# Slot budgets, the z-gate buffer and the weight-chunk order in the attention/LRU hybrid layer

A Trainium2 kernel in Tile, reviewed for correctness before it was run.

## The reference

~~~python
import math
import jax, jax.numpy as jnp
from jax import lax
import numpy as np
D_MODEL = 1024
BATCH = 1
SEQ = 512
DEPTH = 1
D_MIX = D_MODEL
D_ATTN = D_MIX // 2
D_LRU = D_MIX - D_ATTN
HEAD_DIM = 64
N_ATTN_HEADS = D_ATTN // HEAD_DIM
N_LRU_BLOCKS = 8
LRU_BLOCK = D_LRU // N_LRU_BLOCKS
CONV_WIDTH = 4
RG_C = 8.0
MOBA_BLOCK = 256
MOBA_TOPK = 3
Q_CHUNK = 32
D_IN = 4 * D_ATTN + 2 * D_LRU
EPS = 1e-6
kernel_name = "hybrid_moba_rglru_adaln"
def rmsnorm(x, w):
    xf = x.astype(jnp.float32)
    y = xf * lax.rsqrt(jnp.mean(xf * xf, axis=-1, keepdims=True) + EPS)
    return (y * w.astype(jnp.float32)).astype(x.dtype)
def alibi_slopes(n_heads):
    return jnp.exp2(-8.0 * (jnp.arange(n_heads, dtype=jnp.float32) + 1.0) / n_heads)
def moba_attention(q, k, v):
    B, S, H, Dh = q.shape
    n_blk = -(-S // MOBA_BLOCK)
    s_pad = n_blk * MOBA_BLOCK
    k_eff = min(MOBA_TOPK, n_blk)
    pad = ((0, 0), (0, s_pad - S), (0, 0), (0, 0))
    q = jnp.transpose(q, (0, 2, 1, 3))
    k = jnp.transpose(jnp.pad(k, pad), (0, 2, 1, 3))
    v = jnp.transpose(jnp.pad(v, pad), (0, 2, 1, 3))
    k_blocks = k.reshape(B, H, n_blk, MOBA_BLOCK, Dh)
    v_blocks = v.reshape(B, H, n_blk, MOBA_BLOCK, Dh)
    k_mean = jnp.mean(k_blocks.astype(jnp.float32), axis=3)
    scale = Dh ** -0.5
    slopes = alibi_slopes(H)[None, :, None, None]
    blk_ids = jnp.arange(n_blk)
    offs = jnp.arange(MOBA_BLOCK)
    b_ix = jnp.arange(B)[:, None, None, None]
    h_ix = jnp.arange(H)[None, :, None, None]
    n_sel = k_eff * MOBA_BLOCK
    def chunk(ci):
        q0 = ci * Q_CHUNK
        qb = q0 // MOBA_BLOCK
        qc = lax.dynamic_slice_in_dim(q, q0, Q_CHUNK, axis=2).astype(jnp.float32)
        q_pos = q0 + jnp.arange(Q_CHUNK)
        gate = jnp.einsum('bhqd,bhnd->bhqn', qc, k_mean)
        gate = jnp.where(blk_ids < qb, gate, -jnp.inf)
        _, sel = lax.top_k(gate, k_eff)
        valid = sel < qb
        ks = k_blocks[b_ix, h_ix, sel].astype(jnp.float32)
        vs = v_blocks[b_ix, h_ix, sel].astype(jnp.float32)
        k_pos_sel = sel[..., None] * MOBA_BLOCK + offs
        dist_sel = (q_pos[None, None, :, None, None] - k_pos_sel).astype(jnp.float32)
        s_sel = jnp.einsum('bhqd,bhqkpd->bhqkp', qc, ks) * scale - slopes[..., None] * dist_sel
        s_sel = jnp.where(valid[..., None], s_sel, -jnp.inf).reshape(B, H, Q_CHUNK, n_sel)
        k_own = lax.dynamic_slice_in_dim(k, qb * MOBA_BLOCK, MOBA_BLOCK, axis=2).astype(jnp.float32)
        v_own = lax.dynamic_slice_in_dim(v, qb * MOBA_BLOCK, MOBA_BLOCK, axis=2).astype(jnp.float32)
        k_pos_own = qb * MOBA_BLOCK + offs
        dist_own = q_pos[:, None] - k_pos_own[None, :]
        s_own = jnp.einsum('bhqd,bhpd->bhqp', qc, k_own) * scale - slopes * dist_own.astype(jnp.float32)
        s_own = jnp.where(dist_own >= 0, s_own, -jnp.inf)
        p = jax.nn.softmax(jnp.concatenate([s_sel, s_own], axis=-1), axis=-1)
        p_sel = p[..., :n_sel].reshape(B, H, Q_CHUNK, k_eff, MOBA_BLOCK)
        p_own = p[..., n_sel:]
        out = (jnp.einsum('bhqkp,bhqkpd->bhqd', p_sel, vs)
               + jnp.einsum('bhqp,bhpd->bhqd', p_own, v_own))
        return out.astype(q.dtype)
    outs = lax.map(chunk, jnp.arange(S // Q_CHUNK))
    return jnp.transpose(outs, (1, 0, 3, 2, 4)).reshape(B, S, H * Dh)
def rg_lru(xl, conv_w, conv_b, a_w, a_b, x_w, x_b, lam):
    B, S, C = xl.shape
    xc = lax.conv_general_dilated(
        xl, conv_w[:, None, :].astype(xl.dtype), window_strides=(1,),
        padding=[(CONV_WIDTH - 1, 0)], dimension_numbers=('NWC', 'WIO', 'NWC'),
        feature_group_count=C) + conv_b
    xg = xc.reshape(B, S, N_LRU_BLOCKS, LRU_BLOCK)
    r = jax.nn.sigmoid(jnp.einsum('bsgi,gij->bsgj', xg, a_w).reshape(B, S, C) + a_b)
    i = jax.nn.sigmoid(jnp.einsum('bsgi,gij->bsgj', xg, x_w).reshape(B, S, C) + x_b)
    log_a = -RG_C * r.astype(jnp.float32) * jax.nn.softplus(-lam.astype(jnp.float32))
    a = jnp.exp(log_a)
    b = jnp.sqrt(-jnp.expm1(2.0 * log_a)) * (i * xc).astype(jnp.float32)
    def combine(left, right):
        a_l, b_l = left
        a_r, b_r = right
        return a_l * a_r, a_r * b_l + b_r
    _, h = lax.associative_scan(combine, (a, b), axis=1)
    return h.astype(xl.dtype)
def hybrid_layer(x, c, norm_w, ada_w, ada_b, w_in, conv_w, conv_b, rg_a_w, rg_a_b,
                 rg_x_w, rg_x_b, rg_lambda, attn_out_norm_w, lru_out_norm_w, w_out):
    B, S, _ = x.shape
    mod = jax.nn.silu(c) @ ada_w + ada_b
    shift, scale, gate = jnp.split(mod[:, None, :], 3, axis=-1)
    h = rmsnorm(x, norm_w) * (1.0 + scale) + shift
    proj = h @ w_in
    q, k, v, z_attn, x_lru, z_lru = jnp.split(
        proj, [D_ATTN, 2 * D_ATTN, 3 * D_ATTN, 4 * D_ATTN, 4 * D_ATTN + D_LRU], axis=-1)
    hs = (B, S, N_ATTN_HEADS, HEAD_DIM)
    y_attn = moba_attention(q.reshape(hs), k.reshape(hs), v.reshape(hs))
    y_attn = rmsnorm(y_attn, attn_out_norm_w) * jax.nn.silu(z_attn)
    y_lru = rg_lru(x_lru, conv_w, conv_b, rg_a_w, rg_a_b, rg_x_w, rg_x_b, rg_lambda)
    y_lru = rmsnorm(y_lru, lru_out_norm_w) * jax.nn.silu(z_lru)
    y = jnp.concatenate([y_attn, y_lru], axis=-1) @ w_out
    return x + gate * y
def setup_inputs(seed: int = 0) -> dict:
    key = jax.random.key(seed)
    ks = jax.random.split(key, 20)
    f32 = jnp.float32
    L = DEPTH
    nrm = lambda k, shape, s: jax.random.normal(k, shape, f32) * s
    u = jax.random.uniform(ks[13], (L, D_LRU), f32, 0.9, 0.999)
    a0 = u ** (1.0 / RG_C)
    return {
        "x": jax.random.normal(ks[0], (BATCH, SEQ, D_MODEL), f32),
        "c": jax.random.normal(ks[1], (BATCH, D_MODEL), f32),
        "norm_w": 1.0 + nrm(ks[2], (L, D_MODEL), 0.05),
        "ada_w": nrm(ks[3], (L, D_MODEL, 3 * D_MODEL), D_MODEL ** -0.5),
        "ada_b": nrm(ks[4], (L, 3 * D_MODEL), 0.01),
        "w_in": nrm(ks[5], (L, D_MODEL, D_IN), D_MODEL ** -0.5),
        "conv_w": nrm(ks[6], (L, CONV_WIDTH, D_LRU), CONV_WIDTH ** -0.5),
        "conv_b": nrm(ks[7], (L, D_LRU), 0.01),
        "rg_a_w": nrm(ks[8], (L, N_LRU_BLOCKS, LRU_BLOCK, LRU_BLOCK), LRU_BLOCK ** -0.5),
        "rg_a_b": nrm(ks[9], (L, D_LRU), 0.01),
        "rg_x_w": nrm(ks[10], (L, N_LRU_BLOCKS, LRU_BLOCK, LRU_BLOCK), LRU_BLOCK ** -0.5),
        "rg_x_b": nrm(ks[11], (L, D_LRU), 0.01),
        "rg_lambda": jnp.log(a0) - jnp.log1p(-a0),
        "attn_out_norm_w": 1.0 + nrm(ks[14], (L, D_ATTN), 0.05),
        "lru_out_norm_w": 1.0 + nrm(ks[15], (L, D_LRU), 0.05),
        "w_out": nrm(ks[16], (L, D_MIX, D_MODEL), D_MIX ** -0.5),
        "final_norm_w": 1.0 + nrm(ks[17], (D_MODEL,), 0.05),
    }
def reference(x, c, norm_w, ada_w, ada_b, w_in, conv_w, conv_b, rg_a_w, rg_a_b, rg_x_w,
              rg_x_b, rg_lambda, attn_out_norm_w, lru_out_norm_w, w_out, final_norm_w):
    for l in range(DEPTH):
        x = hybrid_layer(x, c, norm_w[l], ada_w[l], ada_b[l], w_in[l], conv_w[l], conv_b[l],
                         rg_a_w[l], rg_a_b[l], rg_x_w[l], rg_x_b[l], rg_lambda[l],
                         attn_out_norm_w[l], lru_out_norm_w[l], w_out[l])
    return rmsnorm(x, final_norm_w)
_drawn_inputs = setup_inputs
def setup_inputs(seed=0):
    import zlib
    import numpy as np
    out = dict(_drawn_inputs(seed))
    spreads = {}
    factors = {'ada_b': 4.631,
     'conv_b': 8.0,
     'rg_a_b': 59.939,
     'rg_x_b': 23.333,
     'attn_out_norm_w': 3.379,
     'lru_out_norm_w': 3.894}
    for name, (base, spread) in spreads.items():
        noise = np.random.default_rng([zlib.crc32(name.encode()), seed]).standard_normal(out[name].shape)
        drawn = base * np.exp(spread * noise) if base else spread * noise
        out[name] = __import__('jax').numpy.asarray(drawn.astype(out[name].dtype))
    for name, factor in factors.items():
        out[name] = (out[name] * factor).astype(out[name].dtype)
    return out
~~~

## The kernel before

This version deadlocked:

~~~text
DeadlockException: Deadlock detected!
Tile p8_170_962 (needed by I-1199, InstTensorTensor from kernel.py::63) is waiting for a slot of tag 'p8' of pool 'sb' (bufs=5); all of that tag's slots are held by p8_112_665, p8_168_959, p8_169_961, p8_182_1040, p8_183_1041.
Tile wh_231_1249 (needed by I-1251, InstActivation from kernel.py::50) is waiting for a slot of tag 'wh' of pool 'sb' (bufs=3); all of that tag's slots are held by wh_216_1164, wh_222_1203, wh_228_1243.
Tile raw_239_1265 (needed by I-1266, InstDMACopy from kernel.py::190) is waiting for a slot of tag 'raw' of pool 'sb' (bufs=3); all of that tag's slots are held by raw_230_1247, raw_233_1253, raw_236_1259.
If the tiles on a line above must be live at the same time, raise bufs= for their tag or give some of them another tag.
  line 504, in kernel: with tile.TileContext(nc) as tc:
~~~

~~~python
from contextlib import ExitStack
import numpy as np
import concourse.bass as bass
import concourse.tile as tile
from concourse import mybir
from concourse._compat import with_exitstack
from concourse.masks import make_identity
F32 = mybir.dt.float32
F32R = mybir.dt.float32r
AF = mybir.ActivationFunctionType
OP = mybir.AluOpType
AX = mybir.AxisListType
P = 128
S = 512
D = 1024
KT = D // P
NT = S // P
HD = 64
EPS = 1e-6
NEG = -3e38
FIRST = [8, 9, 10, 11, 0, 4, 16]
REST = [17, 18, 19, 1, 5, 12, 20, 21, 22, 23, 2, 6, 13, 3, 7, 14, 15]
_V = [("c", 8), ("nw", 8), ("bsh", 8), ("bsc", 8), ("cw", 16), ("cb", 4), ("ba", 4), ("bx", 4),
      ("lam", 4), ("wa", 4), ("wl", 4)]
VOFF, NV = {}, 0
for _n, _w in _V:
    VOFF[_n] = (NV, NV + _w)
    NV += _w
@with_exitstack
def hybrid_kernel(ctx, tc, x, vecs, ada_ss, ada_g, bgate, w1, wt, gw, w_out, fnw, out):
    nc = tc.nc
    V, A, G, T = nc.vector, nc.scalar, nc.gpsimd, nc.tensor
    nosync = mybir.DependencyInfo(mybir.DependencyClass.NoSync, mybir.DependencyReason.DATA)
    cp = ctx.enter_context(tc.tile_pool(name="cp", bufs=1))
    sb = ctx.enter_context(tc.tile_pool(name="sb", bufs=2))
    pp = ctx.enter_context(tc.tile_pool(name="pp", bufs=2, space=bass.MemoryType.PSUM))
    BUFS = {"raw": 3, "wh": 3, "wl": 3, "ada": 4, "h": 8, "qk": 6, "p0": 2, "p1": 2, "p2": 2, "p3": 2, "p8": 5, "tmp": 4,
            "t0h": 2, "t0l": 2, "t1h": 2, "t1l": 2, "t2h": 2, "t2l": 2, "t3": 2}
    cnt = [0]
    def st(shape, tag, dt=F32):
        cnt[0] += 1
        return sb.tile(shape, dt, tag=tag, bufs=BUFS[tag], name=f"{tag}_{cnt[0]}")
    def ps(tag, shape=(P, S)):
        cnt[0] += 1
        return pp.tile(list(shape), F32, tag=tag, bufs=2, name=f"ps_{tag}_{cnt[0]}")
    def const(shape, name, dt=F32):
        return cp.tile(shape, dt, tag=name, name=name)
    runs = {"set": None, "now": [], "before": []}
    def act(o, i, f, group=None, **kw):
        ins = A.activation(o, i, f, **kw)
        if group is not None:
            if runs["set"] != group:
                if runs["now"]:
                    runs["before"] = runs["now"]
                runs["set"], runs["now"] = group, []
            for b in runs["before"]:
                tc.add_manual_dep(ins.ins, b.ins.name, nosync, reason="activation table")
            runs["now"].append(ins)
        return ins
    def f32(ap):
        return ap.bitcast(F32)
    def sub_lo(eng, o, full, hi):
        eng.tensor_tensor(o, full, f32(hi), op=OP.subtract)
    vec = const([P, NV], "vec")
    nc.sync.dma_start(vec, vecs)
    def vc(name, i=None, n=1):
        a, b = VOFF[name]
        return vec[:, a:b] if i is None else vec[:, a + i:a + i + n]
    ident = const([P, P], "ident")
    make_identity(nc, ident)
    ones = const([P, P], "ones")
    G.memset(ones, 1.0)
    eps = const([P, 1], "eps")
    G.memset(eps, EPS)
    mhalf = const([P, NT], "mhalf")
    G.memset(mhalf, -0.5)
    DW = 640
    dist = const([P, DW], "dist")
    G.iota(dist, pattern=[[8, DW]], base=-8 * 384, channel_multiplier=-8, allow_small_or_imprecise_dtypes=True)
    G.affine_select(dist, dist, pattern=[[-1, DW]], base=384, channel_multiplier=1,
                    compare_op=OP.is_ge, fill=NEG)
    lam = vc("lam")
    sp = const([P, 8, 4], "sp")
    ab, m, e, d2, s1, s2, pol, csp = (sp[:, i] for i in range(8))
    V.scalar_tensor_tensor(ab, lam, -1.0, lam, op0=OP.mult, op1=OP.max)
    act(e, ab, AF.Exp, "exp", scale=-1.0)
    V.tensor_scalar(m, lam, -1.0, 0.0, op0=OP.mult, op1=OP.max)
    V.tensor_scalar(d2, e, 2.0, None, op0=OP.add)
    V.reciprocal(d2, d2)
    V.tensor_tensor(s1, e, d2, op=OP.mult)
    V.tensor_tensor(s2, s1, s1, op=OP.mult)
    V.tensor_scalar(pol, s2, 2.0 / 15, 2.0 / 13, op0=OP.mult, op1=OP.add)
    for n in (11, 9, 7, 5, 3, 1):
        V.tensor_tensor(pol, pol, s2, op=OP.mult)
        V.tensor_scalar(pol, pol, 2.0 / n, None, op0=OP.add)
    V.tensor_tensor(pol, pol, s1, op=OP.mult)
    V.tensor_tensor(csp, m, pol, op=OP.add)
    V.tensor_scalar(csp, csp, 8.0, None, op0=OP.mult)
    nsp = const([P, 2, 4], "nsp")
    V.tensor_scalar(nsp[:, 0], csp, -1.0, None, op0=OP.mult)
    V.tensor_scalar(nsp[:, 1], csp, -2.0, None, op0=OP.mult)
    sc = const([P, KT], "sc")
    act(sc, vc("c"), AF.Sigmoid, "sigmoid")
    V.tensor_tensor(sc, sc, vc("c"), op=OP.mult)
    nwb = const([P, KT], "nwb")
    V.scalar_tensor_tensor(nwb, vc("bsc"), 1.0, vc("nw"), op0=OP.add, op1=OP.mult)
    whalf = const([P, 2, 4], "whalf")
    V.tensor_scalar(whalf[:, 0], vc("wa"), 0.5, None, op0=OP.mult)
    V.tensor_scalar(whalf[:, 1], vc("wl"), 0.5, None, op0=OP.mult)
    ada_t = {}
    def load_ada(j):
        ada_t[j] = []
        for h in range(2):
            t = st([P, 4, 2 * P], "ada")
            nc.sync.dma_start(t, ada_ss[j, h])
            ada_t[j].append(t)
    w1raw = {}
    def load_w1(k):
        w1raw[k] = st([P, 7 * P], "raw")
        nc.sync.dma_start(w1raw[k], w1[k])
    load_ada(0)
    xs = []
    for t in range(NT):
        xt = st([P, D], "qk")
        nc.sync.dma_start(xt, x[t * P:(t + 1) * P])
        xs.append(xt)
    load_w1(0)
    load_ada(1)
    load_w1(1)
    xT = [st([P, 4, S], "p8") for _ in range(2)]
    ss = const([P, NT], "ss")
    for t in range(NT):
        junk = st([P, D], "wl")
        act(junk, xs[t], AF.Square, accum_out=ss[:, t:t + 1])
        act(ss[:, t:t + 1], ss[:, t:t + 1], AF.Sqrt, "sqrt", scale=1.0 / D, bias=eps)
        V.reciprocal(ss[:, t:t + 1], ss[:, t:t + 1])
        V.tensor_scalar(xs[t], xs[t], ss[:, t:t + 1], None, op0=OP.mult)
        for h in range(2):
            b = ps(("acc", "pv", "s", "pt")[t], (P, 4, P))
            for i in range(4):
                T.transpose(b[:, i], xs[t][:, (4 * h + i) * P:(4 * h + i + 1) * P], ident)
            dst = xT[h][:, :, t * P:(t + 1) * P]
            if h == 0:
                act(dst, b, AF.Copy)
            else:
                V.tensor_copy(dst, b)
    hh, hl = {}, {}
    hiT = [st([P, 2, S], "h", F32R) for _ in range(4)]
    loT = [st([P, 2, S], "h", F32R) for _ in range(4)]
    AB = const([P, KT, 2], "AB")
    pv4 = [ps("acc"), ps("acc"), ps("pv"), ps("pv")]
    pq0, pk0, pxl0 = ps("s"), ps("s"), ps("pt")
    for j in range(KT):
        if 1 <= j < KT - 1:
            load_ada(j + 1)
            load_w1(j + 1)
        acc = st([P, 2 * P], "tmp")
        for k in range(KT):
            src = ada_t[j][k // 4][:, k % 4]
            if k == 0:
                V.tensor_scalar(acc, src, sc[:, k:k + 1], None, op0=OP.mult)
            else:
                V.scalar_tensor_tensor(acc, src, sc[:, k:k + 1], acc, op0=OP.mult, op1=OP.add)
        pa = ps("pt", (P, 2, P))
        for i in range(2):
            T.transpose(pa[:, i], acc[:, i * P:(i + 1) * P], ident)
        mod = AB[:, j]
        V.tensor_reduce(mod, pa, axis=AX.X, op=OP.add)
        V.tensor_scalar(mod[:, 0:1], mod[:, 0:1], vc("bsh", j), None, op0=OP.add)
        V.scalar_tensor_tensor(mod[:, 1:2], mod[:, 1:2], vc("nw", j), nwb[:, j:j + 1], op0=OP.mult, op1=OP.add)
        hf = st([P, S], "tmp")
        act(hf, xT[j // 4][:, j % 4], AF.Identity, scale=mod[:, 1:2], bias=mod[:, 0:1])
        hh[j], hl[j] = hiT[j // 2][:, j % 2], loT[j // 2][:, j % 2]
        act(hh[j], hf, AF.Copy)
        sub_lo(V, hl[j], hf, hh[j])
        wh = st([P, 7 * P], "wh", F32R)
        wl = st([P, 7 * P], "wl", F32R)
        act(wh, w1raw[j], AF.Copy)
        sub_lo(G, wl, w1raw[j], wh)
        for a_, b_ in ((hh, wh), (hl, wh), (hh, wl)):
            s0 = j == 0 and b_ is wh and a_ is hh
            s1_ = j == KT - 1 and b_ is wl
            for n, pt_ in enumerate((pq0, pk0, pxl0)):
                T.matmul(pt_, b_[:, (4 + n) * P:(5 + n) * P], a_[j], start=s0, stop=s1_)
            for t in range(NT):
                T.matmul(pv4[t], a_[j][:, t * P:(t + 1) * P], b_[:, :4 * P], start=s0, stop=s1_)
    chunks = {}
    def load_chunk(i):
        r = st([P, KT, P], "raw")
        nc.sync.dma_start(r, wt[i])
        h_ = st([P, KT, P], "wh", F32R)
        l_ = st([P, KT, P], "wl", F32R)
        act(h_, r, AF.Copy)
        sub_lo(V if i % 2 else G, l_, r, h_)
        chunks[i] = (h_, l_)
    nxt = [0]
    def ahead(i):
        while nxt[0] < len(REST) and nxt[0] <= i:
            load_chunk(nxt[0])
            nxt[0] += 1
    def project(n, tag="acc"):
        i = REST.index(n)
        ahead(i + 2)
        h_, l_ = chunks.pop(i)
        o = ps(tag)
        for k in range(KT):
            T.matmul(o, h_[:, k], hh[k], start=k == 0, stop=False)
            T.matmul(o, h_[:, k], hl[k], start=False, stop=False)
            T.matmul(o, l_[:, k], hh[k], start=False, stop=k == KT - 1)
        return o
    vh = [const([P, S], f"vh{t}", F32R) for t in range(3)]
    vl = [const([P, S], f"vl{t}", F32R) for t in range(3)]
    v3 = const([P, S], "v3")
    lsum = const([P, 8, NT], "lsum")
    mneg = const([P, 8, NT], "mneg")
    def evac_v():
        for t in range(3):
            act(vh[t], pv4[t], AF.Copy)
            sub_lo(V, vl[t], pv4[t], vh[t])
        act(v3, pv4[3], AF.Copy)
    def evac_qk(p, pq, pk):
        q = st([P, 2, S], "qk", F32R)
        k1 = st([P, 2, S], "qk", F32R)
        k2 = st([P, 2, S], "qk", F32R)
        r = (slice(0, HD), slice(HD, P))
        for i in range(2):
            sl = 2.0 ** (2 * p + i + 1)
            act(q[r[i], i], pq[r[i]], AF.Copy, scale=sl)
            V.scalar_tensor_tensor(q[r[1 - i], i], pq[r[i]], sl, f32(q[r[i], i]), op0=OP.mult, op1=OP.subtract)
        for i in range(2):
            act(k1[r[i], i], pk[r[i]], AF.Copy)
            V.tensor_tensor(k1[r[1 - i], i], pk[r[i]], f32(k1[r[i], i]), op=OP.subtract)
        for i in range(2):
            act(k2[r[1 - i], i], pk[r[i]], AF.Copy)
            V.tensor_tensor(k2[r[i], i], pk[r[i]], f32(k1[r[i], i]), op=OP.subtract)
        return q, k1, k2
    def head_scores(hd, qk):
        p, i = divmod(hd, 2)
        q, k1, k2 = qk
        slope = 2.0 ** -(hd + 1)
        res = []
        for t in range(NT):
            w = (t + 1) * P
            wm = max(w, 2 * P)
            b = ps("s")
            T.matmul(b[:, :wm], q[:, i, t * P:(t + 1) * P], k1[:, i, :wm], start=True, stop=False)
            T.matmul(b[:, :wm], q[:, i, t * P:(t + 1) * P], k2[:, i, :wm], start=False, stop=True)
            pr = st([P, w], f"p{t}")
            V.tensor_tensor_reduce(pr[:, :w], b[:, :w], dist[:, 384 - t * P:384 - t * P + w], scale=-slope / 8,
                                   scalar=3.4e38, op0=OP.add, op1=OP.min, accum_out=mneg[:, hd, t:t + 1])
            act(pr[:, :w], pr[:, :w], AF.Exp, "exp", scale=-1.0, bias=mneg[:, hd, t:t + 1],
                accum_out=lsum[:, hd, t:t + 1])
            V.reciprocal(lsum[:, hd, t:t + 1], lsum[:, hd, t:t + 1])
            G.tensor_scalar(pr[:, :w], pr[:, :w], lsum[:, hd, t:t + 1], 1.0, op0=OP.mult, op1=OP.mult)
            res.append(pr)
        return res
    def head_out(hd, pr):
        p = hd // 2
        pt = []
        for kt in range(NT):
            w = S - kt * P
            b = ps("pt")
            for t in range(kt, NT):
                T.transpose(b[:, (t - kt) * P:(t - kt + 1) * P], pr[t][:, kt * P:(kt + 1) * P], ident)
            if kt < 3:
                h_ = st([P, w], f"t{kt}h", F32R)
                l_ = st([P, w], f"t{kt}l", F32R)
                act(h_, b[:, :w], AF.Copy)
                sub_lo(V, l_, b[:, :w], h_)
                pt.append((h_, l_))
            else:
                f_ = st([P, w], "t3")
                V.tensor_copy(f_, b[:, :w])
                pt.append(f_)
        o = ps("pv")
        vs = slice(p * P, (p + 1) * P)
        for kt in range(3):
            h_, l_ = pt[kt]
            T.matmul(o[:, kt * P:], vh[kt][:, vs], h_, start=kt == 0, stop=False)
            T.matmul(o[:, kt * P:], vh[kt][:, vs], l_, start=False, stop=False)
            T.matmul(o[:, kt * P:], vl[kt][:, vs], h_, start=False, stop=False)
        T.matmul(o[:, 3 * P:], v3[:, vs], pt[3], start=False, stop=True)
        return o
    def gate_z(o, pz):
        t = st([P, S], "tmp")
        act(t, pz, AF.Tanh, "exp", scale=0.5)
        V.scalar_tensor_tensor(o, t, 1.0, pz, op0=OP.add, op1=OP.mult)
    def lru_in(i, pxl, xc):
        act(xc[:, i], pxl, AF.Identity, scale=vc("cw", 12 + i), bias=vc("cb", i))
        for d in range(1, 4):
            V.scalar_tensor_tensor(xc[:, i, d:], pxl[:, :S - d], vc("cw", (3 - d) * 4 + i), xc[:, i, d:],
                                   op0=OP.mult, op1=OP.add)
    def lru_gates(i, xc, r, g):
        xh = st([P, S], "tmp", F32R)
        xl = st([P, S], "tmp", F32R)
        act(xh, xc[:, i], AF.Copy)
        sub_lo(V, xl, xc[:, i], xh)
        for n, (o, bias) in enumerate(((r, "ba"), (g, "bx"))):
            b = ps("acc")
            T.matmul(b, wbh[:, 4 * n + i], xh, start=True, stop=False)
            T.matmul(b, wbh[:, 4 * n + i], xl, start=False, stop=False)
            T.matmul(b, wbl[:, 4 * n + i], xh, start=False, stop=True)
            act(o[:, i], b, AF.Sigmoid, "sigmoid", bias=vc(bias, i))
    wbd = st([P, 8, P], "raw")
    G.memset(wbd, 0.0)
    for g in range(2):
        for h in range(2):
            nc.sync.dma_start(wbd[h * HD:(h + 1) * HD, 4 * g:4 * g + 4, h * HD:(h + 1) * HD], gw[g, h])
    wbh = st([P, 8, P], "wh", F32R)
    wbl = st([P, 8, P], "wl", F32R)
    ahead(1)
    evac_v()
    qk0 = evac_qk(0, pq0, pk0)
    xc = st([P, 4, S], "p8")
    r_ = st([P, 4, S], "p8")
    g_ = st([P, 4, S], "p8")
    lru_in(0, pxl0, xc)
    act(wbh, wbd, AF.Copy)
    sub_lo(G, wbl, wbd, wbh)
    lru_gates(0, xc, r_, g_)
    for i in range(1, 4):
        lru_in(i, project(16 + i), xc)
        lru_gates(i, xc, r_, g_)
    th = st([P, 4, S], "p8")
    a_ = st([P, 4, S], "p8")
    for i in range(4):
        act(th[:, i], r_[:, i], AF.Tanh, "sigmoid", scale=csp[:, i:i + 1])
    for i in range(4):
        act(a_[:, i], r_[:, i], AF.Exp, "exp", scale=nsp[:, 0, i:i + 1])
        act(r_[:, i], r_[:, i], AF.Exp, "exp", scale=nsp[:, 1, i:i + 1])
        V.scalar_tensor_tensor(th[:, i], r_[:, i], 1.0, th[:, i], op0=OP.add, op1=OP.mult)
        G.tensor_tensor(g_[:, i], g_[:, i], xc[:, i], op=OP.mult)
    for i in range(4):
        act(th[:, i], th[:, i], AF.Sqrt, "sqrt")
        G.tensor_tensor(g_[:, i], g_[:, i], th[:, i], op=OP.mult)
        V.tensor_tensor_scan(g_[:, i], a_[:, i], g_[:, i], initial=0.0, op0=OP.mult, op1=OP.add)
    yl = g_
    pr0 = [head_scores(i, qk0) for i in range(2)]
    gi = st([P, D], "ada")
    G.memset(gi, 0.0)
    nc.sync.dma_start(gi[0:1], bgate)
    for k in range(KT):
        t = st([P, D], "ada")
        nc.sync.dma_start(t, ada_g[k * P:(k + 1) * P])
        V.scalar_tensor_tensor(gi, t, sc[:, k:k + 1], gi, op0=OP.mult, op1=OP.add)
    def attend(hd, pr, zs, yzf, yzh, yzl, sq):
        p, i = divmod(hd, 2)
        r = slice(i * HD, (i + 1) * HD)
        o = head_out(hd, pr)
        V.scalar_tensor_tensor(yzf[r], zs[r, p], whalf[r, 0, p:p + 1], o[r], op0=OP.mult, op1=OP.mult)
        act(sq[r], o[r], AF.Square)
    stat = const([P, 2, S], "stat")
    zsa = st([P, 4, S], "p8")
    yz = {}
    def pair(p, qk, pr, filler):
        gate_z(zsa[:, p], project(12 + p))
        if pr is None:
            pr = [head_scores(2 * p + i, qk) for i in range(2)]
        filler()
        yzf = st([P, S], "tmp")
        sq = stat[:, 0] if p == 0 else st([P, S], "tmp")
        for i in range(2):
            attend(2 * p + i, pr[i], zsa, yzf, None, None, sq)
        act(yz["ah"][:, p], yzf, AF.Copy)
        sub_lo(V, yz["al"][:, p], yzf, yz["ah"][:, p])
        if p:
            G.tensor_tensor(stat[:, 0], stat[:, 0], sq, op=OP.add)
    def lru_out(i):
        zs = st([P, S], "tmp")
        gate_z(zs, project(20 + i))
        sq = stat[:, 1] if i == 0 else st([P, S], "tmp")
        act(sq, yl[:, i], AF.Square)
        if i:
            G.tensor_tensor(stat[:, 1], stat[:, 1], sq, op=OP.add)
        V.scalar_tensor_tensor(zs, zs, whalf[:, 1, i:i + 1], yl[:, i], op0=OP.mult, op1=OP.mult)
        act(yz["lh"][:, i], zs, AF.Copy)
        sub_lo(V, yz["ll"][:, i], zs, yz["lh"][:, i])
    rs = const([P, 2, NT], "rs")
    def row_stat(i):
        b = ps("pt", (P, NT, P))
        for t in range(NT):
            T.transpose(b[:, t], stat[:, i, t * P:(t + 1) * P], ident)
        V.tensor_reduce(rs[:, i], b, axis=AX.X, op=OP.add)
        V.tensor_scalar(rs[:, i], rs[:, i], 1.0 / S, EPS, op0=OP.mult, op1=OP.add)
        G.tensor_tensor(rs[:, i], rs[:, i], mhalf, op=OP.pow)
    yz["lh"] = st([P, 4, S], "p8", F32R)
    yz["ll"] = st([P, 4, S], "p8", F32R)
    qk = {}
    def next_qk(p):
        pq = project(p)
        pk = project(4 + p)
        qk[p] = evac_qk(p, pq, pk)
    next_qk(1)
    yz["ah"] = st([P, 4, S], "p8", F32R)
    yz["al"] = st([P, 4, S], "p8", F32R)
    pair(0, qk0, pr0, lambda: None)
    lru_out(0)
    lru_out(1)
    def f1():
        lru_out(2)
        lru_out(3)
        next_qk(2)
    pair(1, qk[1], None, f1)
    pair(2, qk[2], None, lambda: next_qk(3))
    gb = st([P, D], "ada")
    def gate_bcast():
        for n in range(2):
            b = ps("acc")
            T.matmul(b, ones, gi[:, n * S:(n + 1) * S], start=True, stop=True)
            V.tensor_copy(gb[:, n * S:(n + 1) * S], b)
    gate_bcast()
    woh, wol = {}, {}
    where = {4: ("ada", "ada"), 5: ("wh", "wl"), 6: ("wh", "wl"), 7: ("wh", "wl"),
             0: ("h", "h"), 1: ("h", "h"), 2: ("h", "h"), 3: ("h", "h")}
    def load_wo(c):
        r = st([P, D], "raw")
        nc.sync.dma_start(r, w_out[c * P:(c + 1) * P])
        G.tensor_tensor(r, r, gb, op=OP.mult)
        woh[c] = st([P, D], where[c][0], F32R)
        wol[c] = st([P, D], where[c][1], F32R)
        act(woh[c], r, AF.Copy)
        sub_lo(V, wol[c], r, woh[c])
    xo = []
    def fl():
        for c in (4, 5, 6, 7):
            load_wo(c)
    pair(3, qk[3], None, lambda: None)
    fl()
    row_stat(1)
    for c in range(4):
        load_wo(c)
    fw = st([P, D], "raw")
    nc.sync.dma_start(fw, fnw.to_broadcast([P, D]))
    for t in range(NT):
        xt = st([P, D], "qk")
        nc.sync.dma_start(xt, x[t * P:(t + 1) * P])
        xo.append(xt)
    row_stat(0)
    def outproj(b, yh, yl_, c0, t, n):
        ts_, ns = slice(t * P, (t + 1) * P), slice(n * S, (n + 1) * S)
        for i in range(4):
            c = c0 + i
            T.matmul(b, yh[:, i, ts_], woh[c][:, ns], start=i == 0, stop=False)
            T.matmul(b, yl_[:, i, ts_], woh[c][:, ns], start=False, stop=False)
            T.matmul(b, yh[:, i, ts_], wol[c][:, ns], start=False, stop=i == 3)
    fs = const([P, NT, 2], "fs")
    for t in range(NT):
        for n in range(2):
            ns = slice(n * S, (n + 1) * S)
            b = ps("acc")
            outproj(b, yz["lh"], yz["ll"], 4, t, n)
            V.scalar_tensor_tensor(xo[t][:, ns], b, rs[:, 1, t:t + 1], xo[t][:, ns], op0=OP.mult, op1=OP.add)
    for t in range(NT):
        for n in range(2):
            ns = slice(n * S, (n + 1) * S)
            b = ps("s" if n else "pv")
            outproj(b, yz["ah"], yz["al"], 0, t, n)
            V.scalar_tensor_tensor(xo[t][:, ns], b, rs[:, 0, t:t + 1], xo[t][:, ns], op0=OP.mult, op1=OP.add)
            junk = st([P, S], "tmp")
            act(junk, xo[t][:, ns], AF.Square, accum_out=fs[:, t, n:n + 1])
        f = fs[:, t, 0:1]
        V.tensor_tensor(f, f, fs[:, t, 1:2], op=OP.add)
        act(f, f, AF.Sqrt, "sqrt", scale=1.0 / D, bias=eps)
        V.reciprocal(f, f)
        for n in range(2):
            ns = slice(n * S, (n + 1) * S)
            V.scalar_tensor_tensor(xo[t][:, ns], xo[t][:, ns], f, fw[:, ns], op0=OP.mult, op1=OP.mult)
            nc.sync.dma_start(out[t * P:(t + 1) * P, ns], xo[t][:, ns])
def _layout(i):
    g = {k: np.asarray(v) for k, v in i.items()}
    def cols(a):
        return a.reshape(-1, P).T
    ada = g["ada_w"][0]
    w = g["w_in"][0].reshape(KT, P, 24, P)
    parts = {
        "c": cols(g["c"][0]), "nw": cols(g["norm_w"][0]), "bsh": cols(g["ada_b"][0, :D]),
        "bsc": cols(g["ada_b"][0, D:2 * D]), "cw": cols(g["conv_w"][0]), "cb": cols(g["conv_b"][0]),
        "ba": cols(g["rg_a_b"][0]), "bx": cols(g["rg_x_b"][0]), "lam": cols(g["rg_lambda"][0]),
        "wa": cols(g["attn_out_norm_w"][0]), "wl": cols(g["lru_out_norm_w"][0]),
    }
    gates = np.stack([g["rg_a_w"][0], g["rg_x_w"][0]]).reshape(2, 4, 2, HD, HD)
    a = {
        "x": g["x"][0],
        "vecs": np.concatenate([parts[n] for n, _ in _V], axis=1),
        "ada_ss": ada[:, :2 * D].reshape(2, 4, P, 2, KT, P).transpose(4, 0, 2, 1, 3, 5).reshape(KT, 2, P, 4, 2 * P),
        "ada_g": ada[:, 2 * D:],
        "bgate": g["ada_b"][:, 2 * D:],
        "w1": w[:, :, FIRST].reshape(KT, P, len(FIRST) * P),
        "wt": w[:, :, REST].transpose(2, 1, 0, 3),
        "gw": gates.transpose(0, 2, 3, 1, 4),
        "w_out": g["w_out"][0],
        "fnw": g["final_norm_w"].reshape(1, D),
    }
    return {k: np.ascontiguousarray(v) for k, v in a.items()}
def kernel(**inputs):
    import concourse.bacc as _bacc
    from concourse.bass_utils import run_bass_kernel_spmd as _run
    nc = _bacc.Bacc("TRN2", target_bir_lowering=False, num_devices=1)
    arrays, args = {}, []
    for name, a in _layout(inputs).items():
        arrays[f"in_{name}"] = a
        args.append(nc.dram_tensor(f"in_{name}", a.shape, mybir.dt.from_np(a.dtype), kind="ExternalInput").ap())
    o = nc.dram_tensor("out_y", (S, D), F32, kind="ExternalOutput").ap()
    with tile.TileContext(nc) as tc:
        hybrid_kernel(tc, *args, o)
    r = _run(nc, [arrays], core_ids=[0])
    return r.results[0]["out_y"].reshape(1, S, D)
~~~

## The change

The change gives every long-lived buffer of the attention and LRU phases a slot. The four-part attention gate tile `zsa` leaves tag `p8` and becomes a one-row tile per head pair under a new tag `zs`. The list `REST` is reordered so that weight chunks are fetched in exactly the order in which `project` consumes them. The space for `zs` comes from `qk`, which drops from 6 to 5 slots, and `dist` is trimmed to the 512 columns that are read.

~~~diff
--- before.py
+++ after.py
@@ -18,9 +18,9 @@
 HD = 64
 EPS = 1e-6
 NEG = -3e38
 FIRST = [8, 9, 10, 11, 0, 4, 16]
-REST = [17, 18, 19, 1, 5, 12, 20, 21, 22, 23, 2, 6, 13, 3, 7, 14, 15]
+REST = [17, 18, 19, 1, 5, 12, 20, 21, 13, 22, 23, 2, 6, 14, 3, 7, 15]
 _V = [("c", 8), ("nw", 8), ("bsh", 8), ("bsc", 8), ("cw", 16), ("cb", 4), ("ba", 4), ("bx", 4),
       ("lam", 4), ("wa", 4), ("wl", 4)]
 VOFF, NV = {}, 0
 for _n, _w in _V:
@@ -33,9 +33,9 @@
     nosync = mybir.DependencyInfo(mybir.DependencyClass.NoSync, mybir.DependencyReason.DATA)
     cp = ctx.enter_context(tc.tile_pool(name="cp", bufs=1))
     sb = ctx.enter_context(tc.tile_pool(name="sb", bufs=2))
     pp = ctx.enter_context(tc.tile_pool(name="pp", bufs=2, space=bass.MemoryType.PSUM))
-    BUFS = {"raw": 3, "wh": 3, "wl": 3, "ada": 4, "h": 8, "qk": 6, "p0": 2, "p1": 2, "p2": 2, "p3": 2, "p8": 5, "tmp": 4,
+    BUFS = {"raw": 3, "wh": 3, "wl": 3, "ada": 4, "h": 8, "qk": 5, "zs": 2, "p0": 2, "p1": 2, "p2": 2, "p3": 2, "p8": 5, "tmp": 4,
             "t0h": 2, "t0l": 2, "t1h": 2, "t1l": 2, "t2h": 2, "t2l": 2, "t3": 2}
     cnt = [0]
     def st(shape, tag, dt=F32):
         cnt[0] += 1
@@ -73,9 +73,9 @@
     eps = const([P, 1], "eps")
     G.memset(eps, EPS)
     mhalf = const([P, NT], "mhalf")
     G.memset(mhalf, -0.5)
-    DW = 640
+    DW = 512
     dist = const([P, DW], "dist")
     G.iota(dist, pattern=[[8, DW]], base=-8 * 384, channel_multiplier=-8, allow_small_or_imprecise_dtypes=True)
     G.affine_select(dist, dist, pattern=[[-1, DW]], base=384, channel_multiplier=1,
                     compare_op=OP.is_ge, fill=NEG)
@@ -342,26 +342,26 @@
     for k in range(KT):
         t = st([P, D], "ada")
         nc.sync.dma_start(t, ada_g[k * P:(k + 1) * P])
         V.scalar_tensor_tensor(gi, t, sc[:, k:k + 1], gi, op0=OP.mult, op1=OP.add)
-    def attend(hd, pr, zs, yzf, yzh, yzl, sq):
+    def attend(hd, pr, zs, yzf, sq):
         p, i = divmod(hd, 2)
         r = slice(i * HD, (i + 1) * HD)
         o = head_out(hd, pr)
-        V.scalar_tensor_tensor(yzf[r], zs[r, p], whalf[r, 0, p:p + 1], o[r], op0=OP.mult, op1=OP.mult)
+        V.scalar_tensor_tensor(yzf[r], zs[r], whalf[r, 0, p:p + 1], o[r], op0=OP.mult, op1=OP.mult)
         act(sq[r], o[r], AF.Square)
     stat = const([P, 2, S], "stat")
-    zsa = st([P, 4, S], "p8")
     yz = {}
     def pair(p, qk, pr, filler):
-        gate_z(zsa[:, p], project(12 + p))
+        zs = st([P, S], "zs")
+        gate_z(zs, project(12 + p))
         if pr is None:
             pr = [head_scores(2 * p + i, qk) for i in range(2)]
         filler()
         yzf = st([P, S], "tmp")
         sq = stat[:, 0] if p == 0 else st([P, S], "tmp")
         for i in range(2):
-            attend(2 * p + i, pr[i], zsa, yzf, None, None, sq)
+            attend(2 * p + i, pr[i], zs, yzf, sq)
         act(yz["ah"][:, p], yzf, AF.Copy)
         sub_lo(V, yz["al"][:, p], yzf, yz["ah"][:, p])
         if p:
             G.tensor_tensor(stat[:, 0], stat[:, 0], sq, op=OP.add)
~~~

## The check

The check is the build for the chip, then a run in the instruction-level simulator with its race detector on. The run must end, and the outputs must be finite and agree with the reference within bounds. The ways it can end:

A. it passes
B. a data race: two accesses to the same memory (SBUF, PSUM or DRAM) that nothing orders, a PSUM bank conflict among them
C. a semaphore race: a wait that different increments can meet, or an increment or clear that is not ordered with a wait and can change what the wait sees
D. deadlock or hang: instructions wait on each other for ever, whether the build finds the cycle, the simulator stops, or the run times out
E. NaN or inf turns up in an output or on the way
F. wrong values: finite, but they differ from the reference by more than the check allows
G. a read of memory that was never written or still holds another tile's data, or an access out of bounds
H. the build refuses the kernel: no space, an operand or instruction that the hardware rules do not allow, or a check of the builder such as low-precision accumulation
I. the chip stops the program with an error

## The review, before the run

The greatest risk is slots, because the earlier version deadlocked. Tiles of one tag get slots in first-write order. If every tag fits when the code runs strictly in order, the earliest unfinished instruction can always start. The manual activation edges only point backwards, so in that case they add no cycle.

**p8 (5 slots).** First writes run xT, xT, xc, r_, g_, th, a_, ah, al, lh, ll. By `pair(0)` only `g_` (as `yl`) is still live. `pair(0)` then adds ah and al, and `lru_out(0)` adds lh and ll, which makes exactly 5. The reported holders were `g_`, `zsa`, lh, ah and al, with ll waiting, so removing `zsa` from the tag clears that shortage. Earlier, xT×2 plus xc, r_ and g_ is also 5, and xT dies at the end of the first projection loop.

**Chunk order.** The calls are 17, 18, 19, 1, 5, 12, 20, 21, 13, 22, 23, 2, 6, 14, 3, 7, 15. The new `REST` is that list exactly, with all 17 entries. `_layout` and `REST.index(n)` use the same list, so data and index agree. `ahead(i + 2)` therefore holds chunks i, i+1 and i+2 in the three `wh`/`wl` slots. In the old order, 13 sat at index 12, behind chunks consumed only after it.

**wh/wl beside wbh/wbl.** This place deserves the least trust. At `project(17)`, chunks 0 and 1 and `wbh` fill all three slots while `ahead(2)` wants a fourth. The matmuls of `project(17)` need only chunk 0 and an `acc` bank, and `lru_gates(0)` has freed that bank. They can run ahead, release chunk 0 and let chunk 2 in. Projects 18 and 19 repeat this with chunks 1 and 2. `wbh` then ends with `lru_gates(3)`. The old version passed this stage with the same code.

**qk (5 slots).** Four `xs` tiles come first, then three tiles per pair. `head_scores` for a pair precedes the next `next_qk`, so only 3 are needed in order, and `xo` needs 4. An early k2 waits only for older score matmuls.

**Other tags.**
- `zs` needs one live tile per pair and has 2.
- - `tmp` peaks at 2 of 4.
- Each `p{t}` tag holds the two heads of one pair and is freed by `attend` before the next pair's scores.
- - After the first loop, `ada` peaks at gb, woh[4] and wol[4].
- `h` is reused only after `project(15)`.

**PSUM.** Four tags times two one-bank tiles make 8 banks. `pv4`, `pq0`, `pk0`, `pxl0` and `pa` fit them exactly in the first loop. In `head_out` the first matmul starts the whole bank and the later ones accumulate on sub-ranges.

**Space.** The `sb` pool totals 189,440 bytes per partition and `cp` about 22,528, giving 211,968. The Trainium skill's SBUF page leaves about 208 KiB (212,992) after the descriptor scratch. The margin is about 1 KiB, and the total is 512 bytes below the old one.

**dist.** The slice is `384 - t * P` to `384 - t * P + w`. It ends at 512 for every t, so `DW = 512` covers all reads. `wm` widens only the matmul; `dist` and the softmax read `w` columns.

**attend.** `zs[r]` has the same partitions as `yzf[r]`, `whalf[r, 0, p:p+1]` and `o[r]`. Both call and definition dropped the two unused arguments. It takes one PSUM and one SBUF tensor, which VectorE allows.

**Numerics.** With two blocks and top-k 2, MoBA reduces to full causal attention. The masked value scaled by slope/8 stays finite and its exp is 0. The tanh form of `-expm1`, the doubled silu with half weights and the high/low splits check out.

**Races and uninitialised reads.** All ordering comes from Tile, and the manual edges only add order. `stat` halves are written before being summed, and `gi` and `wbd` are memset before their DMAs.

Chances: A 80, B 1, C 1, D 8, E 1, F 4, G 1, H 3, I 1.

Forecast: A

## The result

The version passed the check.

## Why

The deadlock report on the earlier version has three lines, which come down to two shortages: the `raw` line follows from the `wh` line. Counting the numbers that `st` and `ps` hand out ties each line to code.

**p8.** In that version `p8_112` is `g_`, 168 is `zsa`, 169 is lh, 170 is ll, 182 is ah and 183 is al. First writes in code order are:
1. `g_`, in `lru_gates`.
2. `zsa`, in `pair(0)`.
3. ah and al, at the end of `pair(0)`.
4. lh and ll, in `lru_out(0)`.

So ll came sixth and waited for five holders. `g_` is read until `lru_out(3)`, `zsa` until `pair(3)`, and the yz tiles until the output projection. None could end without work that needed ll. Now `zs = st([P, S], "zs")` takes the gate out of the tag, and the live set is `g_`, ah, al, lh and ll: five tiles for `"p8": 5`.

**Weight chunks.** Under the old `REST`, `project(13)` called `ahead(14)`. The counted names make `wh_216`, `wh_222` and `wh_228` chunks 8, 9 and 10, and the waiting `wh_231` chunk 11.
- Chunks 8 and 9 are loaded in `project(20)` and `project(21)`; 10 and 11 are loaded in `project(13)`.
- The matmuls that free chunk 8 belong to `project(22)`, later in the code. Their `acc` tile must be first written after that of `project(13)`.
- `project(13)` needs chunk 12, queued behind 11. That closes a second cycle, with no p8 tile in it.
- `raw_239` is chunk 14, waiting behind the raw tiles of 11, 12 and 13.

The new list equals the call order 17, 18, 19, 1, 5, 12, 20, 21, 13, 22, 23, 2, 6, 14, 3, 7, 15. `ahead(i + 2)` then holds three chunks at most. `_layout` gathers `w[:, :, REST]` from the same list, so data follow the index.

By this count, either repair alone would have left the other cycle (not run).

**wbh.** Around `project(17)`, chunks 0 and 1 and `wbh` fill `wh`, and chunk 2 waits. Of the chunks, the matmuls read only chunk 0, so they can go first and free it. The earlier build got past this stage: it already held slots for chunks 8 to 10.

**qk at 5.** Each pair needs three tiles, and scores come before the next `next_qk` in the code. `xo` needs four. An early k2 waits only on older score matmuls.

**Space.** `sb` is 189,440 bytes per partition and `cp` about 22,528. The two new `zs` slots cost 4,096, which is what dropping one `qk` slot returns. Keeping `"qk": 6` would give 216,064, above the roughly 208 KiB that the Trainium skill's SBUF page calls usable (not run).

**dist.** Each slice ends at `384 - t * P + w`, which is 512 for every t. A `DW` of 384 would have lacked the last 128 columns of every slice (not run).

**attend.** `zs[r]` has the partitions of `yzf[r]` and `o[r]`. A leftover `zs[r, p]` would have picked column p of the new two-dimensional tile (not run).

The pass does not show how much slack the schedule has, nor which repairs would do alone.

## On a chip

Nothing shown measures this version on a chip, neither its values nor its time. The Trainium skill's page "ScalarE: Activation LUTs" reports `exp` off by up to 165 ULP, measured on trn2 for inputs in [1,2). No message shown says whether the simulator models that, so agreement within the bounds on a chip stays open (not run).

## The review in hindsight

The forecast was right. Two steps decided it: naming the five holders of `p8` with ll as the waiter, and comparing the new `REST` with the call order entry by entry. The byte count, the `dist` slice ends and the `qk` lifetimes closed three ways in which the repair itself could have failed.

Two points were thinner than the evidence allowed. The review says only that 13 "sat at index 12, behind chunks consumed only after it". It does not say that this alone closes a cycle through the `acc` order, although the `wh` line of the report can be counted out to exactly those chunks, 8 to 11.

Its opening test, "If every tag fits when the code runs strictly in order", is not met by `wh` at `project(17)`, where four tiles are wanted. The review saw the place and argued it separately, correctly: the matmuls can overtake the stalled load.

## What to carry to other kernels

When a deadlock report lists several tags, count each tile name back to its code line and treat each line as a possible cycle of its own. Then check that the change removes every one of them. For a prefetch list served from a few slots, compare the load order with the order of consumption entry by entry, because one item consumed earlier than its place in the list can fill the slots with chunks that later code must free. After moving a buffer to a new tag, add up the bytes again.
